# A change to a kernel

A Trainium2 kernel in Tile. Each change is traced through the code before it is run; then its result is given, and at the end why.

## The inputs

From the reference program:

~~~python
D_MODEL = 1024
BATCH = 1
SEQ = 128
DEPTH = 2
DEC_BATCH = 1
DEC_SEQ = 512
PAST_LEN = 128
GRID_W = 64
N_DIRS = 2
D_A = D_MODEL // 4
RW_HEAD = 64
H_A = D_A // RW_HEAD
LORA_W = 64
LORA_A = 64
LORA_G = 128
D_B = D_MODEL // 2
DIFF_DH = 64
H_B = D_B // (2 * DIFF_DH)
D_C = D_MODEL // 4
HY_ORDER = 2
HY_DIRS = 2
HY_BANDS = 16
HY_EMB = 1 + 2 * HY_BANDS
HY_FFN = 64
HY_TARGET = 1e-2
HY_SHORT_PCT = 0.3
HY_LONG_PCT = 1.5
D_FF = 4 * D_MODEL
ROPE_BASE = 10000.0
Q_BLOCK = 128
RMS_EPS = 1e-6
GN_EPS = 64e-5
COL_SIZES = (3 * D_A, 2 * LORA_W, 2 * LORA_A, LORA_G, D_B, D_B, D_B, 3 * D_C)
IN_COLS = sum(COL_SIZES)
kernel_name = 'hybrid_rwkv7_diffattn_hyena_dit_step'
_first_inputs = setup_inputs
_narrow_inputs = setup_inputs
~~~

The reference program's inputs, by name, type and shape:

~~~text
x_prompt: float32 [1, 128, 1024]
x_sample: float32 [1, 512, 1024]
state_rwkv: float32 [1, 2, 2, 4, 64, 64]
cache_k: float32 [1, 2, 128, 4, 2, 64]
cache_v: float32 [1, 2, 128, 4, 128]
c: float32 [1, 1024]
c_ctx: float32 [1024]
w_mod: float32 [2, 1024, 6144]
b_mod: float32 [2, 6144]
g_mix_pre: float32 [2, 1024]
g_mix_post: float32 [2, 1024]
g_ffn_pre: float32 [2, 1024]
g_ffn_post: float32 [2, 1024]
w_in: float32 [2, 1024, 3456]
rwkv_conv: float32 [2, 3, 768]
rwkv_w0: float32 [2, 2, 256]
rwkv_w2: float32 [2, 2, 64, 256]
rwkv_a0: float32 [2, 2, 256]
rwkv_a2: float32 [2, 2, 64, 256]
rwkv_g2: float32 [2, 128, 256]
rwkv_kk: float32 [2, 256]
rwkv_ka: float32 [2, 256]
rwkv_rk: float32 [2, 4, 64]
rwkv_ln_w: float32 [2, 256]
rwkv_ln_b: float32 [2, 256]
diff_lq1: float32 [2, 64]
diff_lk1: float32 [2, 64]
diff_lq2: float32 [2, 64]
diff_lk2: float32 [2, 64]
diff_subln: float32 [2, 128]
hy_conv_w: float32 [2, 3, 768]
hy_conv_b: float32 [2, 768]
hy_w1: float32 [2, 33, 64]
hy_b1: float32 [2, 64]
hy_freq: float32 [2, 64]
hy_w2: float32 [2, 64, 64]
hy_b2: float32 [2, 64]
hy_w3: float32 [2, 64, 1024]
hy_decay: float32 [2, 256]
hy_bias: float32 [2, 2, 256]
w_out: float32 [2, 1024, 1024]
w_ff1: float32 [2, 1024, 4096]
w_ff2: float32 [2, 4096, 1024]
~~~

## The kernel

This version passes the check below. Parts that the changes do not touch are left out, as marked.

~~~python
import math
from contextlib import ExitStack
import numpy as np
import concourse.bass as bass
import concourse.tile as tile
from concourse import mybir
F32 = mybir.dt.float32
F32R = mybir.dt.float32r
F16 = mybir.dt.float16
AF = mybir.ActivationFunctionType
ALU = mybir.AluOpType
AX = mybir.AxisListType
PSUM = bass.MemoryType.PSUM
P = 128
NL = 2
TL = 512
TC = 128
T = TL + TC
NT = T // P
D = 1024
KD = D // P
CW = math.exp(-0.5)
MAGIC = 1.5 * 2.0 ** 23
TWO_PI_HI = 6.28125
TWO_PI_LO = 2.0 * math.pi - 6.28125
V_GMP, V_GFP, V_RCONV, V_W0, V_A0, V_KK, V_KA, V_RK, V_LNW, V_LNB = 0, 8, 16, 34, 38, 42, 44, 46, 48, 50
V_HCONV, V_HCB, V_HBIAS, V_SUBLN, V_B1, V_FREQ, V_B2 = 52, 70, 76, 80, 81, 82, 83
NV = 84
def _round12(x):
    m, e = np.frexp(np.asarray(x, np.float64))
    return np.ldexp(np.rint(m * 4096.0) / 4096.0, e)
def _hl(c):
    h = _round12(c)
    return h.astype(np.float32), _round12(c - h).astype(np.float32)
def _consts():
# ... lines 36 to 59 left out
    cs = np.stack([np.tile(np.cos(ang), (2, 1)), np.tile(np.sin(ang) * sgn, (2, 1))], 1)
# ... lines 61 to 82 left out
    def pack(ms):
        out = []
        for m in ms:
            h, l = _hl(m)
            for q in (h, l):
                out.append(q.reshape(-1, P, q.shape[1]).transpose(1, 0, 2).reshape(P, -1))
        return np.ascontiguousarray(np.stack(out, 1).reshape(P, -1))
# ... lines 90 to 94 left out
class Net:
    def __init__(self, ctx, tc, I, O, dbg=None, nl=NL):
        self.ctx, self.tc, self.nc, self.I, self.O = ctx, tc, tc.nc, I, O
        self.dbg = dbg or {}
        self.nl = nl
        self.n = 0
        self.rr = self.nff = 0
    def psum(self, c, **kw):
        for nm, n in kw.items():
            self.n += 1
            setattr(self, nm, c.enter_context(self.tc.tile_pool(name=f"{nm}_{self.n}", bufs=n, space=PSUM,
                                                                reuse_waits="tile")))
    def sb(self, c, name, bufs, side=None):
        self.n += 1
        kw = {} if side is None else {"side": side}
        return c.enter_context(self.tc.tile_pool(name=f"{name}_{self.n}", bufs=bufs, reuse_waits="tile", **kw))
    def t(self, pool, shape, dt=F32, tag=None, nm=None, bufs=None):
        self.n += 1
        nm = nm or tag
        kw = {} if bufs is None else {"bufs": bufs}
        return pool.tile(shape, dt, name=f"{nm}_{self.n}", tag=tag, **kw)
    def split(self, h, l, src, he="v", le="v"):
        self.copy(he, h, src)
        eng = {"v": self.nc.vector, "g": self.nc.gpsimd}[le]
        eng.tensor_tensor(out=l, in0=src, in1=h.bitcast(F32), op=ALU.subtract)
    def copy(self, e, out, in_):
        if e == "a":
            self.nc.scalar.copy(out, in_)
        elif e == "v":
            self.nc.vector.tensor_copy(out, in_)
        else:
            self.nc.gpsimd.tensor_copy(out, in_)
    def pairA(self, dt, nm):
        x = self.t(self.pA, [P, 2, T], dt, "A", nm)
        return x[:, 0], x[:, 1]
    def pb2(self, nm="b2"):
        return self.t(self.b2, [P, 2, 512], F32, "b2", nm)
    def phz(self, nm="hz"):
        return self.t(self.hz, [P, 2, 512], F32, "hz", nm)
    def pb1(self, nm="b1"):
        return self.t(self.b1, [P, 512], F32, "b1", nm)
    def pc1(self, nm="c1"):
        return self.t(self.c1, [P, 512], F32, "c1", nm)
    def tr(self, out, in_):
        self.nc.tensor.transpose(out, in_, self.ident)
    def mm3(self, out, a, b, first, last):
        nc = self.nc
        nc.tensor.matmul(out, a[0], b[0], start=first, stop=False)
        nc.tensor.matmul(out, a[0], b[1], start=False, stop=False)
        nc.tensor.matmul(out, a[1], b[0], start=False, stop=last)
    def hl_tiles(self, pool):
        if pool is None:
            return self.t(self.pwh, [P, 1024], F32R, "wh"), self.t(self.pwl, [P, 1024], F32R, "wl")
        return tuple(self.t(pool, [P, 1024], F32R, tg) for tg in ("sh", "sl"))
    def load_w(self, src, pool=None, he=None):
        nc = self.nc
        r = self.t(self.pwr, [P, 1024], F32, "wr")
        nc.sync.dma_start(r, src)
        h, l = self.hl_tiles(pool)
        self.rr += 1
        self.split(h, l, r, he=he or ("a" if self.rr % 2 else "v"), le="g" if self.rr % 3 == 0 else "v")
        return h, l
    def col(self, i, n=1, p0=0, p1=P):
        return self.vec[p0:p1, i:i + n]
    def setup(self):
        nc, tc, ctx, I = self.nc, self.tc, self.ctx, self.I
        ep = lambda *a, **k: ctx.enter_context(tc.tile_pool(*a, **k))
# ... lines 162 to 168 left out
        def cload(name, shape, dt=F32):
            x = self.t(pc, shape, dt, name)
            (nc.sync if dt == F32 else nc.gpsimd).dma_start(x, I["k_" + name])
            return x
# ... lines 173 to 196 left out
        nc, I = self.nc, self.I
# ... lines 198 to 208 left out
        nlam = self.t(pl, [P, 1], F32, "nlam")
# ... lines 210 to 222 left out
    def mod_bias(self, l, g, pool):
        bm = self.mt(pool, "mbias")
        self.nc.gpsimd.memset(bm, 0.0)
        for j in range(4):
            self.nc.sync.dma_start(bm[32 * j:32 * j + 2], self.I["bmod"][l, g, j])
        return bm
    def mod_group(self, l, g, pool, res):
        nc, I = self.nc, self.I
        bm = None
        ps = self.t(self.pm, [P, 512], F32, self.pmtag, "psmod")
# ... lines 233 to 259 left out
    def mt(self, pool, nm):
        return self.t(pool, [P, 512 if pool is self.pn else T], F32, "S", nm)[:, :512]
    def mod_cols(self, rows):
        ps = self.t(self.pm, [P, 512], F32, self.pmtag, "pscol")
        for q in range(4):
            self.tr(ps[:, q * P:(q + 1) * P], rows[:, q * P:(q + 1) * P])
        v = ps.rearrange("p (q j c) -> p j q c", q=4, j=4)
        return lambda j: lambda a: v[:, j + a, :, 0:2]
    def mod_scale(self, ps, gi, nm, vec):
        g = self.t(self.pl, [P, KD, 2], F32, nm)
        for a in range(2):
            gain = vec[:, gi + 4 * a:gi + 4 * a + 4].unsqueeze(2).to_broadcast([P, 4, 2])
            self.nc.vector.scalar_tensor_tensor(out=g[:, 4 * a:4 * a + 4], in0=ps(a), scalar=1.0, in1=gain,
                                                op0=ALU.add, op1=ALU.mult)
        return g
    def mod_shift(self, ps, nm):
        s = self.t(self.pl, [P, KD, 2], F32, nm)
        for a in range(2):
            self.nc.vector.tensor_copy(s[:, 4 * a:4 * a + 4], ps(a))
        return s
    def mod_rows(self, rows, js):
        d = self.t(self.pd, [2, 1024], F32, f"grow{self.n}")
        for a, j in enumerate(js):
            self.nc.sync.dma_start(d[:, a * 512:a * 512 + 512], rows[32 * j:32 * j + 2])
        return d
    def mod_gate(self, d, pool):
        out = []
        for c in range(2):
            g = self.t(pool, [P, 1024], F32, f"gate{c}", bufs=1)
            self.nc.sync.dma_start(g, d[c:c + 1].partition_broadcast(P))
            out.append(g.rearrange("p (a b) -> p a b", a=2))
        return out
    def mods(self, l, pool):
        rs = []
        yield from self.mod_group(l, 0, pool, rs)
        cols = self.mod_cols(rs[0])
        self.S1 = self.mod_shift(cols(0), "S1")
        self.G1 = self.mod_scale(cols(2), V_GMP, "G1", self.vecs[l])
        yield
# ... lines 299 to 311 left out
    def rstd(self, pool, ss, n, eps, shape, nm="rstd"):
        r = self.t(pool, shape, F32, nm + "m")
        self.nc.gpsimd.tensor_scalar(out=r, in0=ss, scalar1=1.0 / n, scalar2=eps, op0=ALU.mult, op1=ALU.add)
        o = self.t(pool, shape, F32, nm)
        self.last_rstd = self.nc.gpsimd.tensor_tensor(
            out=o, in0=r, in1=self.mhalf[:shape[0]].to_broadcast(shape), op=ALU.pow).ins
        return o
    def denseA(self, src, act, apart=False, he=None):
        h, l = self.load_w(src, he=he)
        ps = self.pb2("psA")
        def mm(k, i, a, b, hf):
            self.nc.tensor.matmul(ps[:, hf, :320], (h, l)[a][:, k * P:(k + 1) * P],
                                  act[b][k][:, hf * 320:hf * 320 + 320],
                                  start=k == 0 and i == 0, stop=k == KD - 1 and i == 2)
        parts = ((0, 0, 0), (1, 0, 1), (2, 1, 0))
# ... lines 327 to 331 left out
        else:
            for k in range(KD):
                for p in parts:
                    for hf in range(2):
                        mm(k, *p, hf)
        return ps[:, :, :320]
    def denseB(self, pss, srcs, act, order=None, need=None, he=None):
        n = len(srcs)
        order = order or range(n)
        for q, i in enumerate(order):
            for k in (2 * i, 2 * i + 1) if need else ():
                need(k)
            w = self.load_w(srcs[i], he=he)
            for j in range(NT):
                self.pairs(pss[j], w, act, i, j, q == 0, q == n - 1)
    def pairs(self, ps, w, act, i, j, first, last):
        for kk in range(2):
            k = 2 * i + kk
            a = (act[0][k][:, j * P:(j + 1) * P], act[1][k][:, j * P:(j + 1) * P])
            b = (w[0][:, kk * 512:kk * 512 + 512], w[1][:, kk * 512:kk * 512 + 512])
            self.mm3(ps, a, b, first and kk == 0, last and kk == 1)
    def five(self):
        return [self.pc1("psB") for _ in range(NT)]
    def dense_apart(self, ws, act):
        n = len(ws)
        for j in range(NT):
            ps = self.pc1("psD")
            for i in range(n):
                self.pairs(ps, ws[i], act, i, j, i == 0, i == n - 1)
            yield j, ps
    def ff_load(self, sa, px):
        w = {"raw": self.t(self.pwr, [P, 1024], F32, "wr", "ffa")}
        self.nc.sync.dma_start(w["raw"], sa)
        self.ff_split(w, w["raw"], ("B11", "B21"), px)
        return w
    def ff_split(self, w, x, nm, px):
        h, l = self.hl_tiles(None if self.nff % 2 else px)
        self.nff += 1
        self.split(h, l, x, "a", "v")
        for i, n in enumerate(nm):
            w[n] = (h[:, i * 512:i * 512 + 512], l[:, i * 512:i * 512 + 512])
    def ff_load_rest(self, w, sb, px):
# ... lines 374 to 377 left out
        t4 = self.t(px, [P, 512], F32, "x4r", bufs=1)
        lo, hi = slice(0, 512), slice(512, 1024)
        sub = lambda o, x, y: nc.gpsimd.tensor_tensor(out=o, in0=x, in1=y, op=ALU.subtract)
        sub(t[:, hi], b[:, hi], b[:, lo])
# ... lines 382 to 389 left out
    def ff_prod(self, w, a):
        ps = self.pc1("psF")[:, :320]
        for i in range(4):
            self.mm3(ps, [x[:, i * P:i * P + P] for x in w], a[i], i == 0, i == 3)
        return ps
# ... lines 395 to 412 left out
    def ff_square(self, r, out):
        for i, (h, l) in enumerate(out):
            x = r[:, i].rearrange("p a t -> p (a t)")
            self.nc.vector.scalar_tensor_tensor(out=x, in0=x, scalar=0.0, in1=x, op0=ALU.max, op1=ALU.mult)
            self.split(h, l, x, "a", "v")
# ... lines 418 to 421 left out
        add = lambda o, a, b, e=nc.vector, op=ALU.add: e.tensor_tensor(out=o, in0=a, in1=b, op=op)
# ... lines 423 to 432 left out
    def ff_first(self, ys):
        A = {"A11": [], "A12": []}
        for y in ys:
            x = self.t(self.pA, [P, 2, 2, 320], F32R, "A", "ffA")
            self.split(x[:, 0], x[:, 1], y[:, :, :320], "a", "v")
            for b in range(2):
                A[("A11", "A12")[b]].append((x[:, 0, b], x[:, 1, b]))
        return A
# ... lines 441 to 472 left out
    def conv(self, u, w0, step, out, bias=None):
        nc = self.nc
        wm, wc, wp = (self.col(w0 + j * step) for j in range(3))
        if bias is None:
            nc.scalar.activation(out, u, AF.Copy, scale=wc)
        else:
            nc.scalar.activation(out, u, AF.Identity, scale=wc, bias=bias)
        for a, b in ((0, TL), (TL, T)):
            nc.vector.scalar_tensor_tensor(out=out[:, a + 1:b], in0=u[:, a:b - 1], scalar=wm, in1=out[:, a + 1:b],
                                           op0=ALU.mult, op1=ALU.add)
            nc.vector.scalar_tensor_tensor(out=out[:, a:b - 1], in0=u[:, a + 1:b], scalar=wp, in1=out[:, a:b - 1],
                                           op0=ALU.mult, op1=ALU.add)
    def h2(self, x):
        return x.rearrange("p (h n) -> p h n", h=2)
    def mm640(self, lhsT, rhs, parts=P):
        ps = self.phz("ps640")
        pairs = lhsT if isinstance(lhsT, list) else [(lhsT, rhs)]
        for hf in range(2):
            for i, (a, b) in enumerate(pairs):
                self.nc.tensor.matmul(ps[:parts, hf, :320], a, b[:, hf * 320:hf * 320 + 320],
                                      start=i == 0, stop=i == len(pairs) - 1)
        return ps[:parts, :, :320]
    def headscale(self, pool, sq, n, eps, fn):
        nc = self.nc
        ps = self.pb1("pshs")
        for j in range(NT):
            nc.tensor.matmul(ps[:, 2 * j:2 * j + 2], sq[:, j * P:(j + 1) * P], self.hsum, start=True, stop=True)
        m = self.t(pool, [P, 2 * NT], F32, "hsm")
        nc.vector.tensor_scalar(out=m, in0=ps[:, :2 * NT], scalar1=1.0 / n, scalar2=eps, op0=ALU.mult, op1=ALU.add)
        r = self.t(pool, [P, 2 * NT], F32, "hsr")
        nc.gpsimd.tensor_tensor(out=r, in0=m, in1=self.mhalf.to_broadcast([P, 2 * NT]), op=ALU.pow)
        rb = sq
        nc.vector.tensor_copy(rb.rearrange("p (j f) -> p j f", f=64), r.unsqueeze(2).to_broadcast([P, 2 * NT, 64]))
        yield
        for a, b in ((0, 384), (384, T)):
            ps = self.pb1("pshb")
            for j in range(a, b, P):
                self.tr(ps[:, j - a:j - a + P], rb[:, j:j + P])
            fn(slice(a, b), ps[:, :b - a])
            yield
    def attention(self, l, pool, head, fill):
        units = []
        stages = (self.at_scores, self.at_values, self.at_out)
        todo = [(h, j) for h in range(4) for j in range(NT)]
        nxt = head
        for n in range(len(todo) + 2):
            if n < len(todo):
                h, j = todo[n]
                if j == 0:
                    head = nxt
                    self.at_v(l, h, head)
                    head["yb"] = self.t(pool, [P, T], F32, "yb", bufs=1)
                if j == 2 and h < 3:
                    nxt = self.at_head(l, h + 1)
                units.append({"j": j, "h": h, "head": head})
            for k, f in enumerate(stages):
                if 0 <= n - k < len(todo):
                    f(units[n - k], pool)
            if n >= 16:
                next(fill, None)
        for _ in fill:
            pass
    def at_tile(self, nm):
        return self.t(self.pA, [P, 2, T], F32, "A", nm)
    def at_head(self, l, h):
        nc, I = self.nc, self.I
        rot = [(i + 16) % 32 for i in range(32)]
        kr = self.at_tile("kr").rearrange("p a t -> p (a t)")
        vq = self.at_tile("vq").rearrange("p a t -> p (a t)")
        nc.sync.dma_start(kr[:, TL:T], I["cache_kT"][l, h])
        nc.sync.dma_start(kr[:, T:T + TC], self.Qd[4 + h][:, TL:])
        nc.sync.dma_start(kr[:, T + TC:T + 2 * TC], self.Qd[h][:, TL:])
        q = vq[:, 768:]
        for isq in range(2):
            u, sh = (self.t(self.pS, [P, T], F32, "S", nm)[:, :TL] for nm in ("ql", "rsh"))
            nc.sync.dma_start(u, self.Qd[h if isq else 4 + h][:, :TL])
            nc.vector.stream_shuffle(sh, u, rot)
            nc.gpsimd.tensor_tensor(out=sh, in0=sh, in1=self.rope[:, 1], op=ALU.mult)
            nc.vector.tensor_tensor(out=u, in0=u, in1=self.rope[:, 0], op=ALU.mult)
            nc.vector.tensor_tensor(out=q if isq else kr[:, :TL], in0=u, in1=sh, op=ALU.add)
        return {"kr": kr, "vq": vq}
    def at_v(self, l, h, head):
        vt = head["vq"][:, :(NT + 1) * P].rearrange("p (j t) -> p j t", t=P)
        hs = slice(h * P, (h + 1) * P)
        self.nc.sync.dma_start(vt[:, :NT], self.Vd[:, :, hs])
        self.nc.sync.dma_start(vt[:, NT], self.I["cache_v"][l][:, hs])
        head["vt"] = vt
    def at_scores(self, u, pool):
        nc, H, j = self.nc, u["head"], u["j"]
        lat = j < 4
        nk = u["nk"] = T if lat else TC
        pm = []
        s = self.t(pool, [P, 2], F32, "asum")
        for m in range(2):
            r = slice(64 * m, 64 * m + 64)
            q = H["vq"][r, 768 + j * P:768 + (j + 1) * P] if lat else H["kr"][r, T + TC:T + 2 * TC]
            ps = self.t(self.pss, [P, 1024], F32, "pss")
            for a, b, o in ((0, TL, 0), (TL, T, TL)) if lat else ((T, T + TC, 0),):
                nc.tensor.matmul(ps[:, o:o + b - a], q, H["kr"][r, a:b], start=True, stop=True)
            mn = self.t(pool, [P, 1], F32, "amin")
            nc.vector.tensor_reduce(out=mn, in_=ps[:, :nk], axis=AX.X, op=ALU.min)
            pe = self.t((self.pwh, self.pwl)[m], [P, 1024], F32, ("wh", "wl")[m], "pexp")[:, :T]
            nc.scalar.activation(pe[:, :nk], ps[:, :nk], AF.Exp, bias=mn, scale=-1.0, accum_out=s[:, m:m + 1])
            pm.append(pe)
        rc = self.t(pool, [P, 1], F32, "arec")
        nc.vector.reciprocal(rc, s[:, 1:2])
        cf = self.t(pool, [P, 1], F32, "acf")
        nc.gpsimd.tensor_scalar(out=cf, in0=s[:, 0:1], scalar1=rc, scalar2=self.nlam, op0=ALU.mult, op1=ALU.mult)
        e0 = u["e0"] = self.t(pool, [P, 1], F32, "ae0", bufs=4)
        nc.gpsimd.tensor_tensor(out=e0, in0=s[:, 0:1], in1=s[:, 0:1], op=ALU.mult)
        w = u["w"] = pm[0]
        nc.vector.scalar_tensor_tensor(out=w[:, :nk], in0=pm[1][:, :nk], scalar=cf, in1=w[:, :nk],
                                       op0=ALU.mult, op1=ALU.add)
    def at_values(self, u, pool):
        nc, w, nk, j = self.nc, u["w"], u["nk"], u["j"]
        wt = self.t(self.pwr, [P, 1024], F32, "wr", "awt")[:, :T]
        for i0 in range(0, nk, TL):
            w_ = min(TL, nk - i0)
            pst = self.pb1("pst")
            for i in range(w_ // P):
                self.tr(pst[:, i * P:(i + 1) * P], w[:, i0 + i * P:i0 + (i + 1) * P])
            self.copy("a" if i0 or j % 2 else "v", wt[:, i0:i0 + w_], pst[:, :w_])
        pso = self.t(self.pso, [P, 512], F32, "pso")[:, :P]
        for i in range(nk // P):
            v = u["head"]["vt"][:, (i if i < 4 else NT) if j < 4 else 4]
            nc.tensor.matmul(pso, wt[:, i * P:(i + 1) * P], v, start=i == 0, stop=i == nk // P - 1)
        o = u["o"] = self.t(pool, [P, P], F32, "ao")
        nc.scalar.copy(o, pso)
    def at_out(self, u, pool):
        nc, o, j, yb = self.nc, u["o"], u["j"], u["head"]["yb"]
        on = self.t(pool, [P, P], F32, "aon")
        ss = self.t(pool, [P, 1], F32, "ass")
        nc.scalar.activation(on, o, AF.Square, accum_out=ss)
        sm = self.t(pool, [P, 1], F32, "asm")
        nc.gpsimd.tensor_scalar(out=sm, in0=u["e0"], scalar1=128e-6, scalar2=ss, op0=ALU.mult, op1=ALU.add)
        r = self.t(pool, [P, 1], F32, "ars")
        nc.gpsimd.tensor_tensor(out=r, in0=sm, in1=self.mhalf, op=ALU.pow)
        nc.gpsimd.tensor_scalar(out=on, in0=o, scalar1=r, scalar2=None, op0=ALU.mult)
        psy = self.t(self.pst, [P, 512], F32, "pst", "psy")[:, :P]
        self.tr(psy, on)
        nc.scalar.activation(yb[:, j * P:(j + 1) * P], psy, AF.Copy, scale=self.slw)
        if j == NT - 1:
            nc.sync.dma_start(self.Yd[2 + u["h"]], yb)
    def emit_mix(self, pool, mix, k):
        if k < 2:
            x = self.rw[k]["mix"]
            mix[0][k], mix[1][k] = x[:, 0], x[:, 1]
            return
        y = self.t(self.pwr, [P, 1024], F32, "wr", "ym")[:, :T]
        self.nc.sync.dma_start(y, self.Yd[k])
        x = self.t(pool, [P, 2, T], F32R, "M", bufs=6)
        self.split(x[:, 0], x[:, 1], y, "a", "g" if k % 3 == 2 else "v")
        mix[0][k], mix[1][k] = x[:, 0], x[:, 1]
        if "mix" in self.dbg:
            self.nc.sync.dma_start(self.dbg["mix"][k], y)
    @staticmethod
    def weave(*gens, back=None):
        gens = list(gens)
        while gens:
            for g in list(gens):
                try:
                    next(g)
                except StopIteration:
                    gens.remove(g)
            if back is not None:
                next(back, None)
    @staticmethod
    def mesh(*gens):
        gens = list(gens)
        while gens:
            for g in list(gens):
                try:
                    next(g)
                    yield
                except StopIteration:
                    gens.remove(g)
    @staticmethod
    def chain(*gens):
        for g in gens:
            yield from g
    def rw_operands(self, l, ur, pool, tmp):
        nc, I = self.nc, self.I
# ... lines 655 to 670 left out
        S = lambda nm: self.t(ptmp, [P, T], F32, "S", nm)
        self.rw = [{"ug": ug, "g2": g2} for _ in range(2)]
        def pair(nm):
            self.npair += 1
            if self.npair > 10:
                return self.t(self.pA, [P, 2, T], F32, "A", nm)
            return self.t(self.pA2, [P, 2, T], F32, "A2", nm)
        def start(p):
            w = self.rw[p]
            r, k, v = (ur[2 * i + p] for i in range(3))
            s = S("ksq")
            nc.scalar.activation(s, k, AF.Square, scale=self.col(V_KK + p))
            kk = S("kk")
            vt = self.t(pk, [P, T], F32, "vt")
            w.update(r=r, k=k, v=v, kk=kk, kds=self.t(pk, [P, T], F32, "bon"),
                     vt=vt.rearrange("p (j t) -> p j t", j=NT), s=[None] * 2, done=set())
            yield from self.headscale(psm, s, 0.25, 4e-12, lambda sl, bc: nc.vector.scalar_tensor_tensor(
                out=kk[:, sl], in0=k[:, sl], scalar=self.col(V_KK + p), in1=bc, op0=ALU.mult, op1=ALU.mult))
            yield from self.tokmajor(vt, v)
        def prep(p):
            return [self.rw_prep(l, p, d, self.rw[p], uw, ua, w2, a2, smask, S, pair, prw, psm) for d in range(2)]
        def tail(p):
            w = self.rw[p]
            toks = [pair("tok") for _ in range(2)]
            for d, tok in enumerate(toks):
                w["s"][d]["tok"] = tok.rearrange("p q (j t) -> p q j t", j=NT)
                for q in range(2):
                    yield from self.tokmajor(tok[:, q], w["s"][d]["BK"][:, q].rearrange("p j t -> p (j t)"))
            kds = w["bon"] = w["kds"]
            nc.vector.scalar_tensor_tensor(out=kds, in0=w["r"], scalar=self.col(V_RK + p), in1=kds,
                                           op0=ALU.mult, op1=ALU.mult)
            yield from self.each640([(self.bones, kds)], lambda sl, ps: nc.vector.tensor_tensor(
                out=kds[:, sl], in0=w["v"][:, sl], in1=ps, op=ALU.mult))
# ... lines 704 to 707 left out
    def rw_begin(self, pool, pG):
        nc = self.nc
        self.bp = [self.t(pool, [P, 2, 2, P], F32, f"bp{i}", bufs=1) for i in range(2)]
        for x in self.bp:
            nc.gpsimd.memset(x, 0.0)
        self.nbp = self.ng = 0
        def groups(p):
            ss = self.rw[p]["s"]
            g = [{"ent": [(ss[d], j) for j in ss[d]["order"][a:a + 2]]} for a in (0, 2) for d in range(2)]
            return g + [{"ent": [(ss[0], 4), (ss[1], 4)]}]
        self.gs = [groups(0), groups(1)]
        self.inv = [self.rw_inverse(G, pG, pool, i) for i, G in enumerate(self.gs[0] + self.gs[1])]
        for g in self.inv[:2]:
            for _ in range(2):
                next(g)
                yield
    def rw_scan(self, l, pool, pG, fin, back):
        nc = self.nc
        def one_dir(p, Gs, d):
            for G, idx in ((Gs[d], (0, 1)), (Gs[2 + d], (0, 1)), (Gs[4], (d,))):
                while "tf" not in G:
                    yield
                yield from self.rw_states(l, p, G, idx, w_[p]["vt"], w_[p]["y5"], w_[p]["done"], pool)
            ready[p] += 1
        def finish_when(p):
            while ready[p] < 2:
                yield
            yield from finish(p)
        def inv_at(g, tick):
            for _ in range(tick):
                yield
            yield from g
# ... lines 740 to 767 left out
    def each640(self, pairs, fn):
        for hf in range(2):
            sl = slice(hf * 320, hf * 320 + 320)
            ps = self.pb1("ps640")[:, :320]
            for i, (a, b) in enumerate(pairs):
                self.nc.tensor.matmul(ps, a, b[:, sl], start=i == 0, stop=i == len(pairs) - 1)
            fn(sl, ps)
            yield
    def rw_prep(self, l, p, d, w, tw, ua, w2, a2, smask, S, pair, pool, psm):
        nc, I = self.nc, self.I
        r, k, kk, kds = w["r"], w["k"], w["kk"], w["kds"]
        fs = slice(p * P, (p + 1) * P)
        v5 = lambda x: x.rearrange("p (j t) -> p j t", j=NT)
        ds_ = slice(64 * d, 64 * d + 64)
        sw, aa = S("sw"), S("aa")
        nc.scalar.activation(self.h2(sw), self.mm640(w2[ds_, fs], tw[ds_]), AF.Tanh, scale=0.5,
# ... lines 784 to 789 left out
        L = S("L")
        sm = smask[:, d].rearrange("p j t -> p (j t)")
        rev = slice(None) if d == 0 else slice(None, None, -1)
        nc.vector.tensor_tensor_scan(out=L[:, rev], data0=sm[:, rev], data1=sw[:, rev], initial=0.0,
                                     op0=ALU.mult, op1=ALU.add)
        mid, end = (63, 127) if d == 0 else (64, 0)
        yield
        pmid = self.t(pool, [P, NT], F32, "pmid", bufs=4)
        nc.scalar.activation(pmid, v5(L)[:, :, mid], AF.Exp, scale=-CW)
        lm = self.t(psm, [P, NT], F32, "lmid")
        nc.vector.tensor_copy(lm, v5(L)[:, :, mid])
        Lc = L
        nc.vector.tensor_tensor(out=v5(L), in0=v5(L), in1=lm.unsqueeze(2).to_broadcast([P, NT, P]), op=ALU.subtract)
        nc.gpsimd.tensor_tensor(out=sw, in0=Lc, in1=sw, op=ALU.subtract)
        yield
        ZR = pair("ZR")
        Z, R = ZR[:, 0], ZR[:, 1]
# ... lines 807 to 815 left out
        BK = pair("BK")
# ... lines 817 to 837 left out
    def tokmajor(self, out, src):
        for a, b in ((0, 384), (384, T)):
            ps = self.pb1("pstr")
            for j in range(a, b, P):
                self.tr(ps[:, j - a:j - a + P], src[:, j:j + P])
            self.nc.scalar.copy(out[:, a:b], ps[:, :b - a])
            yield
    def bank4(self, pool, tag):
        return self.t(pool, [P, 512], F32, tag).rearrange("p (u t) -> p u t", u=4)
    def rw_inverse(self, G, pG, pool, ci):
# ... lines 848 to 874 left out
        H = lambda nm, bufs, dt=F16: self.t(pG, [P, 4, P], dt, nm, bufs=bufs)
# ... lines 876 to 884 left out
        ps = self.bank4(self.px, "px")
# ... lines 886 to 909 left out
        ps = self.bank4(self.px, "px")
# ... lines 911 to 914 left out
        ps = self.bank4(self.px, "px")
# ... lines 916 to 920 left out
    def rw_states(self, l, p, G, idx, vt, yacc, done, pool):
        nc, O = self.nc, self.O
        gb, gk, tf = G["gb"], G["gk"], G["tf"]
        for i in idx:
# ... lines 925 to 935 left out
            X = self.t(pool, [P, P], F32, "sX")
# ... lines 937 to 941 left out
            SA = self.t(pool, [P, P], F32, "sA")
# ... lines 943 to 979 left out
    def sinp(self, pool, out, x, shape):
        nc = self.nc
        q = self.t(pool, shape, F32, "hs", "hq")
        nc.vector.tensor_scalar(out=q, in0=x, scalar1=1.0 / (2.0 * math.pi), scalar2=MAGIC, op0=ALU.mult, op1=ALU.add)
        nc.vector.tensor_scalar(out=q, in0=q, scalar1=-MAGIC, scalar2=None, op0=ALU.add)
        nc.vector.scalar_tensor_tensor(out=x, in0=q, scalar=-TWO_PI_HI, in1=x, op0=ALU.mult, op1=ALU.add)
        nc.vector.scalar_tensor_tensor(out=x, in0=q, scalar=-TWO_PI_LO, in1=x, op0=ALU.mult, op1=ALU.add)
        nc.vector.tensor_scalar(out=x, in0=x, scalar1=3.14159250, scalar2=-3.14159250, op0=ALU.min, op1=ALU.max)
        nc.scalar.activation(out, x, AF.Sin)
    def filter_loads(self, tp, setup, between):
        nc, I = self.nc, self.I
# ... lines 991 to 1039 left out
    def filter_spectra(self, l, f, tp):
# ... lines 1041 to 1043 left out
        for o in range(2):
# ... lines 1045 to 1077 left out
            for cs in range(2):
                sp = [(x[:, cs], y[:, cs]) for x, y in spl]
                F = self.t(tp, [P, 2, 512], F32, "hF", bufs=1)
# ... lines 1081 to 1103 left out
    def cload(self, pool, shape, src, tag, bufs):
        x = self.t(pool, shape, F32R, tag, bufs=bufs)
        self.nc.gpsimd.dma_start(x, src)
        return x
    def hyena_consts(self, pool):
        f = [self.cload(pool, [P, 1024], self.I["k_dftf"][:, i * 1024:(i + 1) * 1024], f"dftf{i}", 1) for i in range(4)]
        f = [x.rearrange("p (q k c) -> p q k c", q=2, k=2) for x in f]
        self.dftf = {(par, cs): f[2 * par + cs] for par in range(2) for cs in range(2)}
        c = self.cload(pool, [P, 1024], self.I["k_dftc"], "dftc", 1)
        self.dftc = c.rearrange("p (s q c) -> p s q c", s=4, q=2)
    def dft_piece(self, pool, src, par, cs):
        i = par * 2 + cs
        x = self.cload(pool, [P, 1024], self.I[src][:, i * 1024:(i + 1) * 1024], "dft", 4)
        return x.rearrange("p (q k c) -> p q k c", q=2, k=2)
    def long_conv(self, l, o, z, gate, pool, last=False):
        nc = self.nc
        nrm = self.nrm[l]
        H = lambda dt, nm: self.t(pool, [P, 512], dt, "H", nm, bufs=13)
        c2 = lambda x: x.rearrange("p (a c) -> p a c", c=256)
        F = []
# ... lines 1124 to 1143 left out
        Z = []
# ... lines 1145 to 1161 left out
        ps = self.pb1("psz")
# ... lines 1163 to 1166 left out
        def cmul(zr, zi, fr, fi, w):
            t1, t2, t3 = (c2(H(F32, "cm"))[:, :w] for _ in range(3))
            nc.vector.tensor_tensor(out=t1, in0=zr, in1=fr, op=ALU.mult)
            nc.gpsimd.tensor_tensor(out=t2, in0=zi, in1=fi, op=ALU.mult)
            nc.vector.tensor_tensor(out=t1, in0=t1, in1=t2, op=ALU.subtract)
            nc.vector.tensor_tensor(out=t3, in0=zr, in1=fi, op=ALU.mult)
            nc.gpsimd.tensor_tensor(out=zi, in0=zi, in1=fr, op=ALU.mult)
            nc.vector.tensor_tensor(out=t3, in0=t3, in1=zi, op=ALU.add)
            return t1, t3
# ... lines 1176 to 1179 left out
        for par in range(2):
            for cs in range(2):
# ... lines 1182 to 1186 left out
                fold[par, cs] = (h, lo)
        cf = []
        for y in yc:
            h, lo = c2(H(F32R, "ch"))[:, :1], c2(H(F32R, "cl"))[:, :1]
            self.split(h, lo, y, "a", "g")
            cf.append((h[:, 0], lo[:, 0]))
        im = {(par, cs): self.dft_piece(pool, "k_dfti", par, cs) for par in range(2) for cs in range(2)}
        outs = []
        for ct in range(2):
            cs_ = slice(ct * P, (ct + 1) * P)
            ps = c2(self.pb1("psz"))
            for par in range(2):
                for cs in range(2):
                    h, lo = fold[par, cs]
                    m = im[par, cs]
                    for ft_ in range(2):
                        self.mm3(ps[:, par], (h[:, ft_, cs_], lo[:, ft_, cs_]), (m[:, 0, ft_], m[:, 1, ft_]),
                                 cs == 0 and ft_ == 0, cs == 1 and ft_ == 1)
            pc_ = self.pb1("psz")
            for cs in range(2):
                self.mm3(pc_[:, :TC], (cf[cs][0][:, cs_], cf[cs][1][:, cs_]),
                         (self.dftc[:, 2 + cs, 0], self.dftc[:, 2 + cs, 1]), cs == 0, cs == 1)
            cv = self.t(pool, [P, T], F32, "hz", bufs=3)
            nc.scalar.activation(cv, z[ct], AF.Copy, scale=self.col(V_HBIAS + 2 * o + ct))
            cc = o * 2 + ct
            cl = cv[:, :TL].rearrange("p (t r) -> p r t", r=2)
            nc.vector.scalar_tensor_tensor(out=cl, in0=ps, scalar=nrm[:, cc:cc + 1], in1=cl, op0=ALU.mult, op1=ALU.add)
            nc.vector.scalar_tensor_tensor(out=cv[:, TL:], in0=pc_[:, :TC], scalar=nrm[:, 4 + cc:5 + cc],
                                           in1=cv[:, TL:], op0=ALU.mult, op1=ALU.add)
            y = cv
            nc.vector.tensor_tensor(out=y, in0=gate[ct], in1=cv, op=ALU.mult)
            outs.append(y)
        return outs
    def hyena(self, l, x, pool):
        c = self.cload(pool, [P, 1024], self.I["k_dftc"], "dftc", 1)
        self.dftc = c.rearrange("p (s q c) -> p s q c", s=4, q=2)
        z1 = self.long_conv(l, 0, x[4:6], x[0:2], pool)
        z2 = self.long_conv(l, 1, z1, x[2:4], pool, True)
        for ct in range(2):
            self.nc.sync.dma_start(self.Yd[6 + ct], z2[ct])
    def postnorm(self, halves, x, gate, pool):
        nc = self.nc
        ss = self.t(pool, [P, 2], F32, "pss")
        ts = [self.t(pool, [P, 512], F32, "ptmp") for _ in range(2)]
        for i in range(2):
# ... lines 1232 to 1239 left out
    def norm_tok(self, x, out, pool, junk=None):
        nc = self.nc
        ss = self.t(pool, [P, 1], F32, "ss")
        kw = {} if junk is None else {"saturate": False}
        nc.scalar.activation(out if junk is None else junk, x, AF.Square, accum_out=ss, **kw)
        r = self.rstd(pool, ss, D, 1e-6, [P, 1])
        nc.scalar.activation(out, x, AF.Copy, scale=r)
    def act_tiles(self):
        x = [self.t(self.pA, [P, 2, T], F32R, "A", f"act{k}") for k in range(KD)]
        return [y[:, 0] for y in x], [y[:, 1] for y in x]
    def norm_raw(self, xn, j0, j1, G, S, ys):
        nc = self.nc
        a, b = j0 * P, j1 * P
        for i in range(4):
            for q in range(2):
                k = i + 4 * q
                y = ys[i][:, q]
                ps = self.pb1("pstr")
                for j in range(j0, j1):
                    self.tr(ps[:, j * P - a:j * P - a + P], xn[j][:, k * P:(k + 1) * P])
                c = int(j0 == 4)
                if c and q or not c and i % 2:
                    nc.vector.tensor_scalar(out=y[:, a:b], in0=ps[:, :b - a], scalar1=G[:, k, c:c + 1],
                                            scalar2=S[:, k, c:c + 1], op0=ALU.mult, op1=ALU.add)
# ... lines 1264 to 1266 left out
    def norm_feat(self, xn, j0, j1, G, S, act, pool, two=False):
# ... lines 1268 to 1270 left out
        for k in range(KD):
            ps = self.pb2("pstr")[:, 0] if two else self.pb1("pstr")
            for j in range(j0, j1):
                self.tr(ps[:, j * P - a:j * P - a + P], xn[j][:, k * P:(k + 1) * P])
            y = self.t(pool, [P, 384], F32, "hT", bufs=3) if two else self.t(pool, [P, 2, T], F32, "ym", "hT")[:, 0]
            m = min(b, TL) - a
            nc.scalar.activation(y[:, :m], ps[:, :m], AF.Identity, scale=G[:, k, 0:1], bias=S[:, k, 0:1])
            if b > TL:
                nc.vector.tensor_scalar(out=y[:, m:w], in0=ps[:, m:w], scalar1=G[:, k, 1:2], scalar2=S[:, k, 1:2],
                                        op0=ALU.mult, op1=ALU.add)
            self.split(act[0][k][:, a:b], act[1][k][:, a:b], y[:, :w], "a" if k % 2 else "v", "g" if k % 4 == 0 else "v")
    def prologue(self, xsrc, setup):
        nc = self.nc
        with ExitStack() as c:
            self.psum(c, b2=2, hz=1)
            ph = self.sb(c, "hf", 2, "right")
            pn = self.pn = self.sb(c, "n", 2)
            px = self.sb(c, "nx", 5)
            self.pm, self.pmtag = self.b2, "b2"
            mods = self.mods(0, pn)
            nets = self.filter_loads(ph, setup, mods)
            xn = []
            def tokens(j):
                x = self.t(px, [P, D], F32, "xl")
                nc.sync.dma_start(x, xsrc[j])
                self.norm_tok(x, x, pn, self.t(px, [P, D], mybir.dt.float8e4, "xj", bufs=1))
                xn.append(x)
# ... lines 1298 to 1304 left out
            act = self.act_tiles()
            self.norm_feat(xn, 0, 3, self.G1, self.S1, act, pn, True)
            self.norm_feat(xn, 3, 5, self.G1, self.S1, act, pn, True)
            with self.tc.issue_after(self.last_rstd):
                self.hyena_consts(ph)
# ... lines 1310 to 1316 left out
    def column(self, l, i, act, out, apart=False, scale=1.0, he=None):
        ps = self.denseA(self.I["w_in"][l, i], act, apart, he)
        self.nc.scalar.activation(self.h2(out), ps, AF.Copy, scale=scale)
        if "u" in self.dbg:
            self.nc.sync.dma_start(self.dbg["u"][i], out)
# ... lines 1322 to 1341 left out
    def qkv_columns(self, l, act, pv):
        nc, I, O = self.nc, self.I, self.O
        for h in range(4):
            for i in (4 + h, h):
                u = self.t(self.pS, [P, T], F32, "S")
                self.column(l, i, act, u, scale=-0.125 if i < 4 else 1.0, he="a")
                nc.sync.dma_start(self.Qd[i], u)
                if i >= 4:
                    nc.sync.dma_start(O["ck"][l, i - 4], u[:, TL:])
                yield
        self.rope = self.t(self.pS, [P, 2, TL], F32, "rope", bufs=1)
        nc.sync.dma_start(self.rope, I["k_rope"].rearrange("p (a b) -> p a b", a=2))
        self.head0 = self.at_head(l, 0)
        x, y = self.pb2("psB"), self.pb2("psB")
        pss = [x[:, 0], x[:, 1], y[:, 0], y[:, 1], self.phz("psB1")[:, 0]]
        self.denseB(pss, [I["w_v"][l, i] for i in range(4)], act, he="a")
        for j in range(NT):
            v = self.t(pv, [P, T], F32, "S", "vs")[:, :512]
            self.copy("v" if j % 2 else "a", v, pss[j])
            nc.sync.dma_start(self.Vd[:, j], v)
            if j == 4:
                nc.sync.dma_start(O["cv"][l], v)
        yield
    def layer(self, l, act, xsrc, xdst):
        nc, tc, I, O = self.nc, self.tc, self.I, self.O
        self.vec = self.vecs[l]
        last = l == self.nl - 1
        self.nlam, self.slw, self.omka, self.hb, self.hka = self.sm[l]
        dram = lambda nm, shape: self.t(self.pd, shape, F32, f"{nm}{l}")
        self.Yd = [dram(f"mix{i}_", [P, T]) for i in range(KD)]
        self.Qd = [dram(f"qk{i}_", [P, T]) for i in range(8)]
        x1d = dram("x1_", [NT, P, D])
        self.Vd = dram("v_", [P, NT, 512])
        late = []
        cR, c = ExitStack(), ExitStack()
        self.pS = self.sb(c, "q", 4, "right")
        pR = self.sb(cR, "ur", 9, "right")
        with ExitStack() as c1:
            self.psum(c1, b2=2, hz=1)
            with ExitStack() as ch:
                ur = self.hyena_rwkv_columns(l, act, pR, self.sb(ch, "hx", 1), ch)
            self.pA2 = self.sb(c, "ra", 10)
            prw = self.sb(c, "rw", 2)
            pk = self.sb(c, "rk", 2)
            ptmp, psm = self.sb(cR, "rt", 7, "right"), self.sb(cR, "rv", 2, "right")
            cols = self.qkv_columns(l, act, ptmp)
            next(cols)
            for n, _ in enumerate(self.rw_operands(l, ur, (pk, prw), (ptmp, psm))):
                if n % 5 == 4:
                    next(cols, None)
            for _ in cols:
                pass
            head0 = self.head0
        cR.close()
        prs, prg = self.sb(c, "rs", 2, "right"), self.sb(c, "rg", 2, "right")
        with ExitStack() as ca:
            self.psum(ca, pss=2, pst=1, pso=1)
            self.attention(l, self.sb(ca, "at", 2), head0, self.rw_begin(prs, prg))
        with c:
            self.psum(c, px=3, pq=2, pm=1)
            self.pmtag = "pm"
            self.rw_scan(l, prs, prg, self.sb(c, "rf", 1), self.mods_late(l, self.pS, late))
        d1, S2, G2, d2 = late
        with ExitStack() as c0:
            self.psum(c0, c1=6)
            pacc = self.sb(c0, "acc", 1, "right")
            acc = [self.t(pacc, [P, D], F32, f"acc{j}") for j in range(NT)]
            pm = self.sb(c0, "nm", 2, "right")
            pwx = self.sb(c0, "wx", 2, "right")
            with ExitStack() as c:
                pM = self.sb(c, "M", 1)
                pw = self.sb(c, "w4", 2)
                px = self.sb(c, "x", 3)
                gate = self.mod_gate(d1, px)
                mix = [[None] * KD, [None] * KD]
                pss = self.five()
                self.denseB(pss, [I["w_out"][l, 0, i] for i in range(4)], mix, (1, 2, 3, 0),
                            lambda k: self.emit_mix(pM, mix, k))
                for j in range(NT):
                    self.copy("a", acc[j][:, :512], pss[j])
                ws = [self.load_w(I["w_out"][l, 1, i], pw if i < 2 else None) for i in range(4)]
                for j, ps in self.dense_apart(ws, mix):
                    x = self.t(px, [P, D], F32, "x")
                    nc.sync.dma_start(x, xsrc[j])
                    self.postnorm([acc[j][:, :512], ps], x, gate[j == 4], pm)
                    nc.sync.dma_start(x1d[j], x)
                    if "x1" in self.dbg:
                        nc.sync.dma_start(self.dbg["x1"][j], x)
                    self.norm_tok(x, acc[j], pm)
                    if j == 2:
                        ys = [self.t(self.pA, [P, 2, T], F32, "A", "yr") if i < 2 else
                              self.t(pm, [P, 2, T], F32, "ym", "yr") for i in range(4)]
                        self.norm_raw(acc, 0, 3, G2, S2, ys)
                        A = self.ff_first(ys)
            last_norm = self.last_rstd
            cx = ExitStack()
            pax = self.sb(cx, "Ax", 6, "right")
            pf = self.sb(c0, "f", 8)
            wsrc = lambda p: (I["w_ff1"][l, 2 * p], I["w_ff1"][l, 2 * p + 1])
            fresh = lambda: [self.t(pf, [P, 2, T], F32R, "f") for _ in range(2)]
            parts = lambda fs: [(x[:, 0], x[:, 1]) for x in fs]
            for ch in range(4):
                f = []
# ... lines 1445 to 1455 left out
                for p in range(len(f), 4):
# ... lines 1457 to 1462 left out
                    else:
                        self.ff_load_rest(w, wsrc(q)[1], pwx)
                    self.ff_pair(w, A, pm, parts(f[p]))
                fs = [x for y in f for x in y]
                fh, fl = [x[:, 0] for x in fs], [x[:, 1] for x in fs]
# ... lines 1468 to 1471 left out
                for hf in range(2):
                    src = [I["w_ff2"][l, ch, hf, i] for i in range(4)]
                    hs = slice(hf * 512, hf * 512 + 512)
                    if ch < 3 or hf == 0:
                        pss = self.five()
                        self.denseB(pss, src, (fh, fl))
                        for j in range(NT):
                            if ch == 0:
                                self.copy("a", acc[j][:, hs], pss[j])
                            else:
                                nc.vector.tensor_tensor(out=acc[j][:, hs], in0=pss[j], in1=acc[j][:, hs], op=ALU.add)
            if not last:
                act = self.act_tiles()
            ws = [self.load_w(x, pwx if i < 2 else px) for i, x in enumerate(src)]
            for j, ps in self.dense_apart(ws, (fh, fl)):
# ... lines 1487 to 1489 left out
                nc.vector.tensor_tensor(out=a, in0=ps, in1=a, op=ALU.add)
                self.postnorm([acc[j][:, :512], a], x, gate[j == 4], pm)
                nc.sync.dma_start(xdst[j], x)
                if not last:
                    self.norm_tok(x, acc[j], pm)
                    if j == 2:
                        self.norm_feat(acc, 0, 3, self.G1, self.S1, act, pm)
            if not last:
                self.norm_feat(acc, 3, 5, self.G1, self.S1, act, pm)
        return act
    def run(self):
        setup = self.setup()
        next(setup)
        x0 = self.I["x"]
        xs = [x0] + [self.t(self.pd, [NT, P, D], F32, f"x2_{l}") for l in range(self.nl - 1)] + [self.O["y"]]
        self.Fd = [self.t(self.pd, [2, 2, P, 1280], F32, f"spec{l}") for l in range(self.nl)]
        act = self.prologue(x0, setup)
        for l in range(self.nl):
            act = self.layer(l, act, xs[l], xs[l + 1])
_COLS_A = list(range(1152, 2176)) + list(range(0, 1152)) + list(range(2688, 3456))
def _arrays(inp):
    A = np.ascontiguousarray
# ... lines 1512 to 1527 left out
    def cols(x):
        return x.reshape(NL, -1, P).transpose(0, 2, 1)
    def pad(x):
        return np.concatenate([x, np.zeros_like(x)], 1)[:, :, None]
# ... lines 1532 to 1543 left out
    r["stT"] = A(g["state_rwkv"][0].transpose(0, 1, 2, 4, 3)).reshape(NL, 2, 2, P, 64)
    r["cache_kT"] = A(g["cache_k"][0].transpose(0, 2, 3, 4, 1)).reshape(NL, 4, P, P)
    r["cache_v"] = A(g["cache_v"][0].reshape(NL, P, 512))
    for k in ("hy_w1", "hy_w2", "hy_w3"):
# ... lines 1548 to 1551 left out
_OUTS = {"y": (NT, P, D), "stT": (NL, 2, 2, P, 64), "ck": (NL, 4, P, P), "cv": (NL, P, 512)}
def _results(o):
    y = o["y"].reshape(T, D)
    st = o["stT"].reshape(NL, 2, 4, 64, 64).transpose(0, 1, 2, 4, 3)[None]
    ck = o["ck"].reshape(NL, 4, 2, 64, P).transpose(0, 4, 1, 2, 3)[None]
    cv = o["cv"].reshape(NL, P, 4, P)[None]
    A = np.ascontiguousarray
    return A(y[None, TL:]), A(y[None, :TL]), A(st), A(ck), A(cv)
def kernel(**inputs):
    import concourse.bacc as bacc
    from concourse.bass_utils import run_bass_kernel_spmd
    arrays = _arrays(inputs)
    nc = bacc.Bacc("TRN2", target_bir_lowering=False, num_devices=1)
    I = {k: nc.dram_tensor(f"in_{k}_dram", v.shape, mybir.dt.from_np(v.dtype), kind="ExternalInput").ap()
         for k, v in arrays.items()}
    O = {k: nc.dram_tensor(f"out_{k}_dram", s, F32, kind="ExternalOutput").ap() for k, s in _OUTS.items()}
    with tile.TileContext(nc, schedule_with_timeline_sim=True) as tc, ExitStack() as ctx:
        Net(ctx, tc, I, O).run()
    r = run_bass_kernel_spmd(nc, [{f"in_{k}_dram": v for k, v in arrays.items()}], core_ids=[0])
    return _results({k: r.results[0][f"out_{k}_dram"] for k in _OUTS})
~~~

## The check

Each version is built for the chip and then run in the instruction-level simulator with its race detector on. The run must end, and the outputs must be finite and agree with the reference within bounds. A version can fail by a data race, a semaphore race, a deadlock, NaN or inf, wrong values, a read of memory that it has not written, or a refusal by the build. The simulator fills memory that was never written with NaN and refuses most reads of bytes that still belong to an earlier tile. Tile gives a tile its slot at its first write; tiles of one tag take their slots in the order in which the code first writes them, while other ready work may be reordered; a deadlock over slots is found when the kernel is built.

## Change 1, to the kernel above

~~~diff
--- before.py
+++ after.py
@@ -563,12 +563,22 @@
         nk = u["nk"] = T if lat else TC
         pm = []
         s = self.t(pool, [P, 2], F32, "asum")
+        both = self.t(self.pss, [P, 1536], F32, "pss")
+        pss = [both[:, 0:T], both[:, 1536 - T:]]
+        if lat:
+            q = H["vq"][:, 768 + j * P:768 + (j + 1) * P]
+            parts = ((0, 0, TL), (1, T - TL, T), (0, TL, T), (1, 0, T - TL))
+        else:
+            q = H["kr"][:, T + TC:T + 2 * TC]
+            parts = ((0, 0, TC), (1, T - TC, T))
+        for m, a, b in parts:
+            r = slice(64 * m, 64 * m + 64)
+            k = H["kr"][r, a:b] if lat else H["kr"][r, T:T + TC]
+            nc.tensor.matmul(pss[m][:, a:b], q[r], k, start=True, stop=True)
+        if not lat:
+            pss = [pss[0][:, :TC], pss[1][:, T - TC:]]
         for m in range(2):
-            r = slice(64 * m, 64 * m + 64)
-            q = H["vq"][r, 768 + j * P:768 + (j + 1) * P] if lat else H["kr"][r, T + TC:T + 2 * TC]
-            ps = self.t(self.pss, [P, 1024], F32, "pss")
-            for a, b, o in ((0, TL, 0), (TL, T, TL)) if lat else ((T, T + TC, 0),):
-                nc.tensor.matmul(ps[:, o:o + b - a], q, H["kr"][r, a:b], start=True, stop=True)
+            ps = pss[m]
             mn = self.t(pool, [P, 1], F32, "amin")
             nc.vector.tensor_reduce(out=mn, in_=ps[:, :nk], axis=AX.X, op=ALU.min)
             pe = self.t((self.pwh, self.pwl)[m], [P, 1024], F32, ("wh", "wl")[m], "pexp")[:, :T]
@@ -577,7 +587,7 @@
         rc = self.t(pool, [P, 1], F32, "arec")
         nc.vector.reciprocal(rc, s[:, 1:2])
         cf = self.t(pool, [P, 1], F32, "acf")
-        nc.gpsimd.tensor_scalar(out=cf, in0=s[:, 0:1], scalar1=rc, scalar2=self.nlam, op0=ALU.mult, op1=ALU.mult)
+        nc.vector.scalar_tensor_tensor(out=cf, in0=s[:, 0:1], scalar=rc, in1=self.nlam, op0=ALU.mult, op1=ALU.mult)
         e0 = u["e0"] = self.t(pool, [P, 1], F32, "ae0", bufs=4)
         nc.gpsimd.tensor_tensor(out=e0, in0=s[:, 0:1], in1=s[:, 0:1], op=ALU.mult)
         w = u["w"] = pm[0]
@@ -592,7 +602,7 @@
             for i in range(w_ // P):
                 self.tr(pst[:, i * P:(i + 1) * P], w[:, i0 + i * P:i0 + (i + 1) * P])
             self.copy("a" if i0 or j % 2 else "v", wt[:, i0:i0 + w_], pst[:, :w_])
-        pso = self.t(self.pso, [P, 512], F32, "pso")[:, :P]
+        pso = self.pb1("pso")[:, :P]
         for i in range(nk // P):
             v = u["head"]["vt"][:, (i if i < 4 else NT) if j < 4 else 4]
             nc.tensor.matmul(pso, wt[:, i * P:(i + 1) * P], v, start=i == 0, stop=i == nk // P - 1)
@@ -608,7 +618,7 @@
         r = self.t(pool, [P, 1], F32, "ars")
         nc.gpsimd.tensor_tensor(out=r, in0=sm, in1=self.mhalf, op=ALU.pow)
         nc.gpsimd.tensor_scalar(out=on, in0=o, scalar1=r, scalar2=None, op0=ALU.mult)
-        psy = self.t(self.pst, [P, 512], F32, "pst", "psy")[:, :P]
+        psy = self.pb1("psy")[:, :P]
         self.tr(psy, on)
         nc.scalar.activation(yb[:, j * P:(j + 1) * P], psy, AF.Copy, scale=self.slw)
         if j == NT - 1:
@@ -1395,7 +1405,7 @@
         cR.close()
         prs, prg = self.sb(c, "rs", 2, "right"), self.sb(c, "rg", 2, "right")
         with ExitStack() as ca:
-            self.psum(ca, pss=2, pst=1, pso=1)
+            self.psum(ca, pss=2)
             self.attention(l, self.sb(ca, "at", 2), head0, self.rw_begin(prs, prg))
         with c:
             self.psum(c, px=3, pq=2, pm=1)
~~~

### Trace

1. Hunks in order.
- `at_scores`, scores: one PSUM tile `both` [P, 1536] fp32 of tag "pss" replaces two [P, 1024] tiles. The views are `both[:, 0:640]` and `both[:, 896:1536]`. All matmuls of both halves `m` are issued before the reductions.
- `at_scores`, loop: `ps = pss[m]`; the per-`m` allocation and matmuls are removed.
- `cf`: moves from GpSimd `tensor_scalar` to VectorE `scalar_tensor_tensor`, with `self.nlam` as `in1`.
- `pso` in `at_values`: from pool `self.pso` to `self.pb1` (pool `self.b1`, tag "b1").
- `psy` in `at_out`: from pool `self.pst` to `self.pb1`.
- `layer`: the attention scope opens only `pss=2`.

2. PSUM space. The Trainium skill, "PSUM — Partial Sum Buffer", gives 8 banks of 2 KiB per partition.
- Before: `pss` took 2 × 4 KiB = 4 banks, `pst` 1 and `pso` 1, so 6 banks.
- `at_values` already calls `self.pb1("pst")` during attention, and no printed `self.psum(...)` call creates `b1`. Its creation is left out.
- The feed-forward scope opens `c1=6` while `norm_raw` uses `pb1`, so `b1` holds at most 2 banks if it is live there. The scan scope, `px=3, pq=2, pm=1`, also totals 6.
- After: `both` is 1536 × 4 = 6144 bytes, 3 banks, and two slots make 6 banks. The total equals the old total, 12288 bytes. It fits.

3. Does anything still use the removed pools? `self.pst` and `self.pso` appear in the printed code only on the two changed lines. `rw_inverse`, driven by `fill` during attention, uses `self.bank4(self.px, "px")` at lines 885, 910 and 915. `rw_begin` advances the first two generators by two steps only, and `self.px` is created after attention. The first part of `rw_inverse` (lines 848 to 874) is left out; the printed lines show no use of the removed pools.

4. Does each matmul stay in one bank? The banks of `both` are columns 0–511 (bank 0), 512–1023 (bank 1) and 1024–1535 (bank 2). For `lat` (j = 0..3), in issue order:
- (0, 0, 512): columns 0–511, bank 0, q and k on partitions 0–63.
- (1, 128, 640): columns 896+128 = 1024 to 1535, bank 2, partitions 64–127.
- (0, 512, 640): columns 512–639, bank 1, partitions 0–63.
- (1, 0, 128): columns 896–1023, bank 1, partitions 64–127.

For j = 4: (0, 0, 128) writes columns 0–127 in bank 0, and (1, 512, 640) writes columns 1408–1535 in bank 2. Every output lies inside one bank and is at most 512 wide.

5. Values and coverage.
- For `lat`, `k = H["kr"][r, a:b]` lands at view columns a:b, so view column c holds key c as before. Half 0 is covered by 0–512 and 512–640, half 1 by 128–640 and 0–128. `ps[:, :nk]` with nk = 640 reads only written columns.
- For j = 4 the views become `pss[0][:, :128]` and `pss[1][:, 512:]`, 128 columns each, exactly those written. k is `kr[r, 640:768]` and q is `kr[r, 768:896]`, the same slices as before.
- Columns 640–895 are never written and never read.
- `start=True` on the fourth matmul clears the written-bits of bank 1 but not the data of columns 512–639. Nothing accumulates there afterwards, so the values stand.

6. Do two row tiles write one bank together? The third matmul has its operands at partition 0 and the fourth at partition 64, each with 64 contraction rows.
- The Trainium skill, "TensorE: Matmul & The Clock Gate", states that the row position follows the operands' start partition. It also states that matmuls in distinct row groups run concurrently, starting a few nanoseconds apart, although they start and end in program order. So these two are different row tiles and overlap in time.
- Both outputs have M = 128 (q[r] is 64 × 128), so both cover all four quadrants. Both lie in bank 1: columns 512–639 and 896–1023, 128 fp32 columns each.
- The PSUM page states that different row tiles may not access the same bank at the same time and that software must synchronise them. It reports error 1004 for such writes at four or more columns per matmul.
- Is there an order between them? They are adjacent on the TensorE queue and write disjoint addresses. Tile's bank tracking serialises pairs of two different engines; two TensorE instructions get queue order only. The fourth matmul's inputs `vq` and `kr`, rows 64–127, were already awaited by the second, so it waits for nothing new.
- The old code gave each `m` its own tile, and two live tiles never share a bank. That separation is what the removed block provided.
- Finding: the first unit, h = 0, j = 0, has two unordered writes from different row tiles into bank 1, and so does every `lat` unit. The first and second matmuls (banks 0 and 2) and the second and third (banks 2 and 1) do not share a bank. Unit j = 4 touches only banks 0 and 2.

7. Readers of bank 1. VectorE `tensor_reduce` for m = 1 reads columns 896–1535 while ScalarE `activation` for m = 0 may read 0–639; both touch bank 1. These are two engines within one tensor, which Tile's bank tracking serialises, at a cost in overlap only. An operand spanning several banks is as before: the old 640-column read spanned two.

8. `cf`. The result is (s0 × rc) × nlam, the same product. `nlam` is [P, 1] fp32 in SBUF. `s[:, 0:1]`, `rc` and `nlam` all start at partition 0, so the same-start rule for SBUF inputs is met. `rc` is written by the preceding VectorE `reciprocal`, and `cf` is read by a later VectorE instruction. Both are tracked read-after-write dependencies for which Tile emits waits.

9. Slots of tag "b1". In a steady `lat` trip the write order is `pst` (i0 = 0), `pst` (i0 = 512), `pso`, `psy`.
- Each `pst` is freed by its `copy` into `wt`.
- `pso` needs `wt`, that is both copies, which are earlier in the order, and `nc.scalar.copy(o, pso)` frees it.
- `psy` needs `on`, built from the previous unit's `o`, and its activation frees it.
- No tile's release needs a later "b1" tile, so even one slot would make progress.
- The accumulation over i = 0..4 into `pso` owns its bank, since live tiles do not share one. At n = 20 and 21 only the later stages remain, in the same pattern.

10. Slots of tag "pss". Each `both` is freed by its two activations, which need "wh" and "wl" slots. Those are freed by the transposes of `w` and the combine in earlier units, as before. No cycle appears.

11. Weighing. Space, coverage, values, operand legality and slots all close. The fault that remains is in step 6: back-to-back matmuls from row tiles 0 and 64 write the same bank with queue order only, on every schedule that keeps them adjacent, from the first attention unit of layer 0. The forecast is a PSUM bank conflict reported as a data race. Nothing printed provides a wait or an explicit drain between those two matmuls.

Verdict before the run: it fails with a data race (chance of passing: 20 in 100).

### Result

The version failed with a data race.

~~~text
PsumBankConflict: PSUM bank conflict (core 0): PE WRITE(pss_742_3671) and the earlier PE WRITE(pss_742_3671) both use PSUM bank 1, partitions 0-31, and nothing orders them: the earlier instruction is PE instruction #1927 and engine PE is only synchronized with PE instructions through #1922. PSUM collision: two Tensor Engine matmuls from different row tiles (stationary operands at SBUF partitions 0 and 64, tiling mode 64x128) write the same PSUM bank quadrant (partitions 0-127 and 0-127) without ordering. The PE array runs different row tiles of one tiling mode concurrently; on trn2 this is NRT error 1004 (PSUM_COLLISION) at 4 or more fp32 columns per matmul and silently wrong sums at 1-2 columns.
Prior Instruction I-3674 :  PE Matmult out=[dt.float32@pss_742_3671_set+512:[[1536, 128], [1, 128]]] in=[dt.float32@kr_688_3391_set+512:[[1280, 64], [1, 128]], dt.float32@vq_689_3392_set+768:[[1280, 64], [1, 128]]] start_tensor_calc=True stop_tensor_calc=True tile_size=(64, 128) tile_position=(0, 0) 
Current Instruction I-3675 :  PE Matmult out=[dt.float32@pss_742_3671_set+896:[[1536, 128], [1, 128]]] in=[dt.float32@kr_688_3391_set+81920:[[1280, 64], [1, 128]], dt.float32@vq_689_3392_set+82688:[[1280, 64], [1, 128]]] start_tensor_calc=True stop_tensor_calc=True tile_size=(64, 128) tile_position=(64, 0)  update:S[PE_49]+=2
~~~

## Trying a fix

Step 6 found this: I-3674 is the third matmul (`pss_742_3671`+512, tile position (0, 0)), I-3675 the fourth (+896, (64, 0)), both in bank 1. PE #1927 lies beyond the synchronized #1922. The repair must put another engine's tracked bank-1 access between them; three banks force the sharing.

~~~diff
--- before.py
+++ after.py
@@ -568,5 +568,5 @@
         if lat:
             q = H["vq"][:, 768 + j * P:768 + (j + 1) * P]
-            parts = ((0, 0, TL), (1, T - TL, T), (0, TL, T), (1, 0, T - TL))
+            parts = ((0, 0, TL), (1, T - TL, T), (0, TL, T))
         else:
             q = H["kr"][:, T + TC:T + 2 * TC]
@@ -582,4 +582,6 @@
             mn = self.t(pool, [P, 1], F32, "amin")
             nc.vector.tensor_reduce(out=mn, in_=ps[:, :nk], axis=AX.X, op=ALU.min)
+            if lat and m == 0:
+                nc.tensor.matmul(pss[1][:, 0:T - TL], q[64:P], H["kr"][64:P, 0:T - TL], start=True, stop=True)
             pe = self.t((self.pwh, self.pwl)[m], [P, 1024], F32, ("wh", "wl")[m], "pexp")[:, :T]
             nc.scalar.activation(pe[:, :nk], ps[:, :nk], AF.Exp, bias=mn, scale=-1.0, accum_out=s[:, m:m + 1])
~~~

The `m == 0` reduction waits for the third matmul, and bank tracking makes the moved matmul wait for that reduction, so the two row tiles are ordered through VectorE. Space stays at six banks and every column is still written before its read. The new wait needs only an "amin" slot freed by an earlier unit, so no cycle arises. The risks are bank tracking that misses disjoint columns, or a hidden later fault; both look small. Chance of passing: 86 in 100.

The patched version passed the check.

The pass bears out that VectorE's `m == 0` reduction now stands between the two bank-1 writes; the patched version was not run on a chip. The patch cures the fault with the three-bank layout kept. It gives up an overlap: the last score matmul of a `lat` unit waits for that reduction, and the `m == 0` activation, which reads bank 1 too, comes after that matmul. The "must" before the run was too strong: any wait that makes the fourth matmul start after the third has completed would order the two writes, and another engine's access to bank 1 is one way to get it. No run tested the change's other hunks alone.

## Why change 1 failed

The rule is in the Trainium skill, "PSUM — Partial Sum Buffer": different row tiles may not access one bank at once, and software must order them. The original kernel was protected because each `m` had its own tile. A chip would be harmed too: that page reports error 1004 at four or more fp32 columns per matmul, and these write 128.

The trace in hindsight. Step 6 decided it and holds: it named the two matmuls, their row tiles and the bank. That the unit is h = 0 of layer 0 is likely, not named by the message. Steps 2, 3 and 9 rested on left-out lines: the creation of `b1` and the first part of `rw_inverse`. The build succeeded, which settles space, slot deadlock and use of the removed pools. The patched version leaves `cf`, `pso` and `psy` unchanged, which supports steps 8 and 9 in the simulator. It also keeps the columns and operands of step 5 and moves only the fourth matmul, so its pass supports the values claimed there, and it relies on the bank tracking of step 7. The failing version's own values were not compared.

To carry over. When matmuls whose operands start at different partitions (here 0 and 64) are merged into one PSUM tile, map each output's columns to its 512-column fp32 bank. No 32-partition quadrant of a bank may receive writes from two row tiles of one tiling mode with only TensorE queue order between them, even at disjoint columns; here both outputs cover all four quadrants.
